# A change to a kernel

A Trainium2 kernel in raw Bass. Each change is traced through the code before it is run; then its result is given, and at the end why.

## The inputs

From the reference program:

~~~python
D_MODEL = 1024
BATCH = 1
SEQ = 128
DEPTH = 2
DEC_BATCH = 1
DEC_SEQ = 256
PAST_LEN = 128
GRID_W = 64
N_EVEN = (DEPTH + 1) // 2
N_ODD = DEPTH // 2
EPS = 1e-6
GLA_HEADS = 4
GLA_DK = 64
GLA_DV = 128
GLA_LOWRANK = 16
GLA_GATE_TEMP = 16.0
GLA_CHUNK = 64
ATT_HEADS = 8
ATT_KV_HEADS = 2
ATT_GROUP = ATT_HEADS // ATT_KV_HEADS
ATT_HD = 64
WINDOW = 128
ATT_BLOCK = 128
ROPE_BASE = 10000.0
ROPE_AXIS_DIMS = ATT_HD // 2
NEG = -1e30
IN_WIDTHS = (GLA_HEADS * GLA_DK, GLA_HEADS * GLA_DK, GLA_HEADS * GLA_DV, GLA_HEADS * GLA_DV,
             ATT_HEADS * ATT_HD, ATT_KV_HEADS * ATT_HD, ATT_KV_HEADS * ATT_HD, 2 * GLA_LOWRANK)
IN_WIDTH = sum(IN_WIDTHS)
IN_SPLITS = tuple(int(v) for v in np.cumsum(IN_WIDTHS)[:-1])
MIX_WIDTH = GLA_HEADS * GLA_DV + ATT_HEADS * ATT_HD
RWKV_HEAD = 64
RWKV_HEADS = D_MODEL // RWKV_HEAD
W_LORA = 64
A_LORA = 64
G_LORA = 128
RWKV_LN_EPS = 64e-5
N_GROUPS = 4
EXP_PER_GROUP = 4
N_EXPERTS = N_GROUPS * EXP_PER_GROUP
TOP_K = 2
~~~

The reference program's inputs, by name, type and shape:

~~~text
x_prompt: float32 [1, 128, 1024]
x_sample: float32 [1, 256, 1024]
c: float32 [1, 1024]
cache_attn_k: float32 [1, 1, 128, 2, 64]
cache_attn_v: float32 [1, 1, 128, 2, 64]
state_gla: float32 [1, 1, 2, 4, 64, 128]
state_rwkv: float32 [1, 1, 2, 16, 64, 64]
c_ctx: float32 [1024]
ada_w: float32 [2, 1024, 6144]
ada_b: float32 [2, 6144]
norm_mix: float32 [2, 1024]
norm_ffn: float32 [2, 1024]
norm_out: float32 [1024]
ev_w_in: float32 [1, 1024, 2336]
ev_w_out: float32 [1, 1024, 1024]
gla_dec_w: float32 [1, 2, 16, 256]
gla_dec_b: float32 [1, 2, 256]
gla_norm: float32 [1, 128]
att_sink: float32 [1, 8]
rw_mu: float32 [1, 6, 1024]
rw_wr: float32 [1, 1024, 1024]
rw_wk: float32 [1, 1024, 1024]
rw_wv: float32 [1, 1024, 1024]
rw_wo: float32 [1, 1024, 1024]
rw_w0: float32 [1, 2, 1024]
rw_w1: float32 [1, 2, 1024, 64]
rw_w2: float32 [1, 2, 64, 1024]
rw_a0: float32 [1, 2, 1024]
rw_a1: float32 [1, 2, 1024, 64]
rw_a2: float32 [1, 2, 64, 1024]
rw_g1: float32 [1, 1024, 128]
rw_g2: float32 [1, 128, 1024]
rw_kk: float32 [1, 1024]
rw_ka: float32 [1, 1024]
rw_rk: float32 [1, 16, 64]
rw_lnx_w: float32 [1, 1024]
rw_lnx_b: float32 [1, 1024]
moe_w_grp: float32 [2, 1024, 4]
moe_b_grp: float32 [2, 4]
moe_w_exp: float32 [2, 1024, 16]
moe_b_exp: float32 [2, 16]
moe_w_gate: float32 [2, 16, 1024, 512]
moe_w_up: float32 [2, 16, 1024, 512]
moe_w_down: float32 [2, 16, 512, 1024]
~~~

## The kernel

This version passes the check below. Parts that the changes do not touch are left out, as marked.

~~~python
from contextlib import ExitStack
import numpy as np
import concourse.bass as bass
from concourse import mybir
F32 = mybir.dt.float32
I32 = mybir.dt.int32
U32 = mybir.dt.uint32
ALU = mybir.AluOpType
ACT = mybir.ActivationFunctionType
AX = mybir.AxisListType.X
P = 128
D = 1024
KC = D // P
# ... lines 14 to 19 left out
HD = 64
CH = 64
NCH = T // CH
# ... lines 23 to 27 left out
CAP = 96
# ... lines 29 to 31 left out
SLOTS = 2 * T
# ... lines 33 to 64 left out
LEVELS = (1, 2, 4, 8, 16, 32)
C_ID = 0
C_ONES = C_ID + P
C_HEADS = C_ONES + P
C_INCL = C_HEADS + P
C_STRICT = C_INCL + 2 * CH
C_LEV = C_STRICT + 2 * CH
# ... lines 72 to 126 left out
    for half in (0, 32):
# ... lines 128 to 139 left out
    def __init__(self, eng, sem, past=None):
        self.eng, self.sem, self.past, self.n, self.at = eng, sem, past, 0, 0
# ... lines 142 to 144 left out
    def inc(self, ins):
        ins.then_inc(self.sem, 1)
        self.n += 1
    def wait(self):
        self.eng.wait_ge(self.sem, self.at + self.n)
        if self.past is not None:
            self.eng.sem_inc(self.past, 1)
    def enter(self, i, per):
        self.start, self.per = self.n, per
        self.at = i * per
# ... lines 155 to 157 left out
        self.at = 0
def build(nc, xT, cst, rcst, vec, sinkr, ckT, cv, zgla, zrwkv, wrt, brt, dec2, wa2, wstream,
          yT, kT_out, vT_out, gla_out, rwkv_out):
    ctx = ExitStack()
    def sb(name, words):
        return ctx.enter_context(nc.sbuf_tensor(name, [P, words], F32))
    def sem(name):
        return ctx.enter_context(nc.semaphore(name))
    def lent(name):
        return nc.alloc_semaphore(name=name)
    with ctx:
# ... lines 169 to 171 left out
        C = sb("consts", C_N)
# ... lines 173 to 177 left out
        ps = ctx.enter_context(nc.psum_tensor("ps", [P, 8 * 512], F32))
# ... lines 179 to 182 left out
        ident = C[:, C_ID:C_ID + P]
        ones = C[:, C_ONES:C_ONES + P]
        heads = C[:, C_HEADS:C_HEADS + P]
        def bank(b, cols=T, at=0):
            return ps[:, b * 512 + at:b * 512 + at + cols]
# ... lines 188 to 223 left out
        def linear(pe, at, chunks, rhs, ready, freed, rhs_wait=None, last_of=2, first=0):
# ... lines 225 to 242 left out
        dve_o, act_o = Order(nc.vector, s_dve), Order(nc.scalar, s_act)
# ... lines 244 to 501 left out
        S = area(at_tmp, 3 * T, b=3, t=T)
# ... lines 503 to 644 left out
        def lanes_at(s):
            return [(a, d, n[s]) for a, (d, n) in enumerate(LANES) if s < len(n)]
        FIRST = (0, 4, 8, 10)
        halves = (slice(0, HD), slice(HD, P))
# ... lines 649 to 902 left out
        def out_block(l, at, src, end, name, done=()):
# ... lines 904 to 941 left out
        def moe_block(l, at, end, squares):
# ... lines 943 to 1021 left out
            rows = nc.dram_tensor(tag + "rows", (SLOTS + CAP + 1, D), F32).ap()
# ... lines 1023 to 1179 left out
            with nc.Block() as block:
# ... lines 1181 to 1188 left out
                def gathered_pe(pe):
# ... lines 1190 to 1196 left out
                    def turn_sorted():
# ... lines 1198 to 1202 left out
                        for g in range(12):
                            b, half = divmod(g, 2)
# ... lines 1205 to 1356 left out
                def gathered_dve(dve):
                    order = Order(dve, s_ord)
# ... lines 1359 to 1513 left out
                def general_dve(dve):
                    order = Order(dve, s_ord)
# ... lines 1516 to 1582 left out
        RT, KT, VT, GG = (area(take(KC * T), KC * T, k=KC, t=T) for _ in range(4))
# ... lines 1584 to 1596 left out
        AR = area(take(2 * U2), 2 * U2, d=2, n=NCH, x=2, i=CH)
        KB = area(take(2 * U2), 2 * U2, d=2, n=NCH, g=2, i=CH)
        assert a_[0] == KC * T
        ATF, PF, ODF = (area(take(U2), U2) for _ in range(3))
        AB, BK = (area(take(2 * U2), 2 * U2, g=2, d=2, n=NCH, i=CH) for _ in range(2))
        OS = area(take(U2), U2, x=2 * NCH, i=CH)
# ... lines 1603 to 1605 left out
        KK, KK2, KKB = (area(take(T), T) for _ in range(3))
        ZF = area(take(2 * HD), 2 * HD, d=2, v=HD)
        E = area(take(2 * NCH * (CH + 1)), 2 * NCH * (CH + 1), d=2, n=NCH, i=CH + 1)
        EW = area(take(4 * NCH), 4 * NCH, b=2, d=2, n=NCH)
        SBM = area(take(2 * CH), 2 * CH, d=2, i=CH)
        NLM = area(take(2 * 32), 2 * 32, d=2, j=32)
# ... lines 1612 to 1620 left out
        AF, DTF, SF, M1F = (spare_ring(U2) for _ in range(4))
        KBE = spare_ring(2 * U2).rearrange("p (x i) -> p x i", i=P)
        DC, DTC = (SF[:, x * T:x * T + T].rearrange("p (d n j) -> p d n j", d=2, j=32) for x in range(2))
        RM = spare_ring(2 * U2).rearrange("p (g d n i) -> p g d n i", g=2, d=2, i=CH)
        RH = spare_ring(4 * HD).rearrange("p (a v) -> p a v", a=4)
        ZV = spare_ring(2 * U2).rearrange("p (g x v) -> p g x v", g=2, v=HD)
        def dt(v):
            return v.rearrange("p (d t) -> p d t", d=2)
        def dn(v):
            return v.rearrange("p (d n i) -> p d n i", d=2, n=NCH)
        def of_pair(v, j):
            return v[:, j, :]
# ... lines 1633 to 1641 left out
        OD = dt(ODF)
        NLEV = len(LEVELS) - 1
        (s_lo, s_sg, s_kd, s_ksq, s_kss, s_kr, s_krr, s_cum, s_ex2, s_op) = (
            sem("rw_" + name) for name in (
# ... lines 1646 to 1655 stand in the diff
        def msk1(at, d):
            return C[:, at + d * CH:at + d * CH + CH].unsqueeze(1).broadcast_to([P, NCH, CH])
# ... lines 1658 to 1665 stand in the diff
            if more < w:
                to.append((more, w, ZF[halves[g]]))
            return to
        def next_state(s, g, a):
            more = len(lanes_at(s + 1))
            return ZV[halves[g], g, FIRST[s + 1] + a] if a < more else ZF[halves[g], a - more]
        def out_pool(pool, b):
            pool.wait_ge(s_rstd, b + 1)
            pool_o(pool.tensor_tensor(OD[:, 0], OD[:, 0], OD[:, 1], ALU.mult))
            pool_o(pool.tensor_scalar(OD[:, 0], OD[:, 0], pair_vec(b, 7), pair_vec(b, 8), ALU.mult, ALU.add))
            pool.wait_ge(s_bon, b + 1)
            pool_o(pool.tensor_tensor(OD[:, 0], OD[:, 0], of_pair(KT, b), ALU.add))
            pool.tensor_tensor(of_pair(OT, b), OD[:, 0], of_pair(GG, b), ALU.mult).then_inc(s_pd, 1)
        def inputs_act(act, j):
            act.activation(KK, of_pair(KT, j), ACT.Copy, scale=pair_vec(j, 4))
            act.activation(KK2, of_pair(KT, j), ACT.Square, scale=pair_vec(j, 4)).then_inc(s_ksq, 1)
        def sigmoids_act(act, j, banks, us):
            for u in us:
                act.wait_ge(s_lo, j * 4 + (u + 1))
                act.activation(dt((LDF, KKAF)[u // 2])[:, u % 2], bank(banks[u]), ACT.Sigmoid,
                               bias=pair_vec(j, u)).then_inc(s_sg, 1)
        def factors_act(act, j):
            act.wait_ge(s_sg, j * 4 + 4)
            act.activation(KDF, KKAF, ACT.Identity, bias=pair_vec(j, 9), scale=pair_vec(j, 5)).then_inc(s_kd, 1)
            act.preload_act_table_set("natural_log_exp_and_others")
        def root_act(act, j, at=SIDE):
            act.wait_ge(s_kss, j + 1)
            act.activation(KK2, bank(at), ACT.Ln, bias=C[:, C_TINY:C_TINY + 1]).then_inc(s_kr, 1)
            act.wait_ge(s_kr, j + 1)
            act.activation(KK2, KK2, ACT.Exp, scale=-0.5).then_inc(s_krr, 1)
        def exps_act(act, j):
            act.wait_ge(s_cum, j + 1)
            for d in range(2):
                act.activation(e_incl(d), dn(BF)[:, d], ACT.Exp, scale=-HALF_DECAY)
            act.activation(LDF, BF, ACT.Exp, scale=HALF_DECAY).then_inc(s_ex2, 1)
# ... lines 1701 to 1713 stand in the diff
            else:
                pool.wait_ge(s_ma, c * 3 + 3)
                pool.wait_ge(s_cc, c + 1)
            for d in range(2):
                pool_o.inc(pool.tensor_tensor(AR[:, d, :, 1, :], e_incl(d), per_chunk(of_pair(RT, j)), ALU.mult))
                pool_o.inc(pool.tensor_tensor(AR[:, d, :, 0, :], e_excl(d), per_chunk(KK), ALU.mult))
                pool_o.inc(pool.tensor_copy(EW[:, j % 2, d], E[:, d, :, CH * (1 - d)]))
            pool_o.wait()
# ... lines 1722 to 1734 stand in the diff
            for d in range(2):
                pool_o.inc(pool.tensor_tensor(KBE[:, NCH * d:NCH * d + NCH], KB[:, d].rearrange("p n g i -> p n (g i)"),
                                              EW[:, j % 2, d].unsqueeze(2).broadcast_to([P, NCH, P]), ALU.mult))
            pool_o.wait()
            pool.sem_inc(s_op2, 1)
        def scan_dve(dve, j, d):
            way = slice(None, None, 1 - 2 * d)
            dve.wait_ge(s_sg, j * 4 + (d + 1))
            ins = dve.tensor_tensor_scan(dt(BF)[:, d, way], C[:, C_KEEP:C_KEEP + T], dt(LDF)[:, d, way], 0.0,
                                         ALU.mult, ALU.add)
            if d:
                ins.then_inc(s_cum, 1)
        def lora_pe(pe, j, u, b):
# ... lines 1748 to 1754 stand in the diff
            MIX = (0, 2, 1, 4, 3, 5)
            @block.gpsimd
            def _(pool):
# ... lines 1758 to 1775 left out
            def _(dve):
# ... lines 1777 to 1782 left out
                for x, mu in enumerate(MIX):
                    if x >= 2:
                        dve.wait_ge(s_pj, done[x])
                    for k in range(KC):
                        if x == 0 and k % 4 == 0:
                            half = slice(k, k + 4)
# ... lines 1789 to 1818 left out
            def _(pe):
# ... lines 1820 to 1848 left out
                pe.wait_ge(s_wa, 16)
                for u in range(4):
                    lora_pe(pe, 0, u, FIRST_BANKS[u])
# ... lines 1852 to 1857 stand in the diff
                values(6)
                values(7)
                pe.wait_ge(s_kr, 1)
# ... lines 1861 to 1864 left out
            def _(act):
# ... lines 1866 to 1874 left out
                for m in range(16):
                    stored(m, (RT, KT)[m // 8][:, m % 8, :], bank(m % 8))
                    if m % 2 == 1:
                        act.sem_inc(w_used, 1)
                stored(16, LH[:, 0, :], bank(0), ACT.Tanh)
                stored(17, LH[:, 1, :], bank(1))
                act.sem_inc(w_used, 1)
# ... lines 1882 to 1889 left out
                for m in range(2, KC):
                    stored(19 + m, VT[:, m, :], bank(m))
                    if m % 2 == 1:
                        act.sem_inc(w_used, 1)
# ... lines 1894 to 1898 left out
                act.sem_inc(w_used, 1)
        (s_si, s_op2, s_ma, s_af, s_raw, s_m1,
         s_cc, s_inv, s_dt, s_ll, s_ls, s_lr, s_mk, s_bo, s_bon, s_rt, s_vr, s_kt, s_bk, s_rh, s_rhs, s_so, s_sv, s_sw, s_st,
         s_zu, s_zd, s_oz, s_ozc, s_out, s_os, s_osum, s_mean, s_cen, s_osq, s_var2, s_vs, s_rstd, s_pd, s_po) = (
            sem("rw_" + name) for name in (
# ... lines 1904 to 1913 left out
        s_po = [s_po, sem("rw_odd_pair_state_out")]
        s_si = [s_si, sem("rw_odd_pair_state_in")]
        with nc.Block() as block:
# ... lines 1917 to 1923 stand in the diff
                    sp.dma_start(rwkv_out[c], ZF).then_inc(s_po[c % 2], 16)
                for b in range(2):
                    sp.wait_ge(s_po[b], 16 * KC // 2)
            def squares_act(act, b):
                act.wait_ge(s_cen, b + 1)
                act.activation(OD[:, 1], OD[:, 0], ACT.Square).then_inc(s_osq, 1)
            def scale_act(act, b):
                act.wait_ge(s_var2, b + 1)
# ... lines 1932 to 1957 stand in the diff
                for x in range(3):
                    act.wait_ge(s_rt, c * 3 + (x + 1))
                    rows = bank(SIDE, 4 * P)[0:HD].rearrange("p (a g k) -> p a g k", g=2, k=HD)
# ... lines 1961 to 1976 stand in the diff
                    w, x = len(ln), FIRST[s]
                    if s:
# ... lines 1979 to 1985 stand in the diff
                        for g in range(2):
                            for a, d, n in ln:
                                last = act.activation(next_state(s, g, a), ZV[halves[g], g, x + a], ACT.Copy,
                                                      scale=EW[halves[g], c % 2, d, n:n + 1])
                        last.then_inc(s_zd, 1)
# ... lines 1991 to 2004 stand in the diff
            def _(pool):
                scaled_pool(pool, 0, None)
                for c in range(KC - 1):
                    prep_pool(pool, c + 1, c - 1 if c else None, c)
                    scaled_pool(pool, c + 1, c)
                out_pool(pool, KC - 2)
                out_pool(pool, KC - 1)
            def mask_dve(dve, c, x, g):
                h = halves[1 - g]
                if (x, g) == (0, 0):
                    dve.wait_ge(s_ma, c * 3 + 3)
                v, at = ((AB, C_STRICT), (RM, C_INCL))[x]
                ins = dve.tensor_tensor(v[h, g], MATS[h, :, :, x, :], msk(at)[h], ALU.mult)
                if (x, g) == (1, 1):
                    ins.then_inc(s_mk, 1)
            def sum_dve(dve, b):
                if b:
                    dve.wait_ge(s_pd, b)
                at = {(d, n): FIRST[s] + a for s in range(4) for a, d, n in lanes_at(s)}
                for n in range(0, NCH, 2):
                    there, back = ((at[d, n], at[d, n + 1]) for d in range(2))
                    one, two = (OS[:, p if q > p else p:(q + 1 if q > p else q - 1 if q else None):q - p]
                                for p, q in (there, back))
                    last = dve.tensor_tensor(per_chunk(OD[:, 0])[:, n:n + 2], one, two, ALU.add)
                last.then_inc(s_osum, 1)
            def centre_dve(dve, b):
# ... lines 2031 to 2126 stand in the diff
                pe.wait_ge(s_bon, b + 1)
                pe.wait_ge(s_osum, b + 1)
                pe.matmul(bank(SIDE), heads, OD[:, 0], start=True, stop=True).then_inc(s_mean, 1)
# ... lines 2130 to 2269 stand in the diff
        moe_block(1, AT_MOE1, N_TILES, squares1)
        s_yk, s_yp = sem("last_rows_ready"), sem("last_rows_normalised")
        with nc.Block() as block:
            BY_VECTOR = 6
# ... lines 2274 to 2283 left out
            def _(act):
# ... lines 2285 to 2287 left out
                act_o.wait()
# ... lines 2289 to 2350 left out
    for l, at in ((0, AT_MOE0), (1, AT_MOE1)):
# ... lines 2352 to 2383 left out
~~~

## The check

Each version is built for the chip and then run in the instruction-level simulator with its race detector on. The run must end, and the outputs must be finite and agree with the reference within bounds. A version can fail by a data race, a semaphore race, a deadlock, NaN or inf, wrong values, a read of memory that it has not written, or a refusal by the build. The simulator fills memory that was never written with NaN and refuses most reads of bytes that still belong to an earlier tile.

## Change 1, to the kernel above

~~~diff
--- before.py
+++ after.py
@@ -1646,10 +1646,12 @@
                 "lora_products_ready", "lora_sigmoids_ready", "key_factors_ready", "kk_squares_ready",
                 "kk_square_sums_ready", "kk_logs_ready", "kk_scale_ready", "log_decay_summed", "decay_exps_ready",
                 "operands_ready"))
+        s_kkb, s_zc = sem("rw_bonus_factors_ready"), sem("rw_zero_states_ready")
         pool_o = Order(nc.gpsimd, s_pool)
         NINV, NLL = 2 * (NLEV + 1), 2 * NLEV
-        LEFT_BANKS, RIGHT_BANKS, SIDE = (3, 7), (4, 5), 6
-        LORA_BANKS, FIRST_BANKS, FIRST_SIDE = (4, 5, 7, SIDE), (3, 4, 5, 6), 0
+        LEFT_BANKS, RIGHT_BANKS, SIDE = (4, 5), (4, 5), 6
+        STATE_BANK, SOLVED_BANK = 3, 7
+        LORA_BANKS, FIRST_BANKS, FIRST_SIDE = (3, 7, 3, 7), (3, 4, 5, 6), 0
         MATS = ps[:, 0:2 * U2].rearrange("p (d n x i) -> p d n x i", d=2, n=NCH, x=2)
         def msk(at):
             return C[:, at:at + 2 * CH].rearrange("p (d i) -> p d i", d=2).unsqueeze(2).broadcast_to([P, 2, NCH, CH])
@@ -1658,8 +1660,8 @@
         halves = (slice(0, HD), slice(HD, P))
         chunks = [(d, n) for d in range(2) for n in range(NCH)]
         by_d = (chunks[:NCH], chunks[NCH:])
-        def lanes_of(b, w, h):
-            return bank(b, w * HD)[h].rearrange("p (a v) -> p a v", v=HD)
+        def lanes_of(b, w, h, at=0):
+            return bank(b, w * HD, at)[h].rearrange("p (a v) -> p a v", v=HD)
         def next_states(s, g):
             w, more = len(lanes_at(s)), len(lanes_at(s + 1))
             to = [(0, more, ZV[halves[g], g, FIRST[s + 1]:FIRST[s + 1] + more])]
@@ -1701,13 +1703,11 @@
         def prep_pool(pool, j, b, c):
             k_ = of_pair(KT, j)
             kb, kkb = (v.unsqueeze(1).broadcast_to([P, 2, T]) for v in (k_, KK))
+            pool.wait_ge(s_krr, j + 1)
+            pool_o(pool.tensor_tensor(KK, KK, KK2, ALU.mult))
             pool.wait_ge(s_kd, j + 1)
             pool_o.inc(pool.tensor_tensor(dt(KDF), dt(KDF), kb, ALU.mult))
-            pool.wait_ge(s_krr, j + 1)
-            pool_o(pool.tensor_tensor(KK, KK, KK2, ALU.mult))
             pool_o.inc(pool.tensor_tensor(dt(KKAF), dt(KKAF), kkb, ALU.mult))
-            if b is not None:
-                out_pool(pool, b)
             pool.wait_ge(s_ex2, j + 1)
             if c is None:
                 pool.wait_ge(s_xm, 6)
@@ -1722,13 +1722,16 @@
             for g, h in enumerate(halves):
                 pool_o.inc(pool.tensor_tensor(KB[h, :, :, g, :], dn(KKAF)[h], dn(LDF)[h], ALU.mult))
                 pool_o.inc(pool.tensor_tensor(KB[h, :, :, 1 - g, :], dn(KDF)[h], dn(LDF)[h], ALU.mult))
-                pool_o.wait()
+            pool_o.wait()
+            pool.sem_inc(s_op, 1)
+            if b is not None:
+                out_pool(pool, b)
             if c is not None:
                 pool.wait_ge(s_bo, c + 1)
             pool_o(pool.tensor_tensor(KKB, dt(KDF)[:, 0], dt(KDF)[:, 1], ALU.add))
             pool_o(pool.tensor_scalar(KKB, KKB, pair_vec(j, 6), None, ALU.mult))
             pool_o(pool.tensor_tensor(KKB, KKB, of_pair(RT, j), ALU.mult))
-            pool.sem_inc(s_op, 1)
+            pool.sem_inc(s_kkb, 1)
         def scaled_pool(pool, j, c):
             if c is not None:
                 pool.wait_ge(s_kt, c * 3 + 3)
@@ -1748,7 +1751,6 @@
             g, d = u // 2, u % 2
             pe.matmul(bank(b), WA2[halves[d], g, j], LH[halves[d], g], start=True, stop=True).then_inc(s_lo, 1)
         def norm_pe(pe, j, at=SIDE):
-            pe.wait_ge(s_sg, j * 4 + 4)
             pe.wait_ge(s_ksq, j + 1)
             pe.matmul(bank(at), heads, KK2, start=True, stop=True).then_inc(s_kss, 1)
         with nc.Block() as block:
@@ -1852,6 +1854,7 @@
                 values(2)
                 pe.wait_ge(s_sg, 1)
                 values(3)
+                pe.wait_ge(s_sg, 4)
                 norm_pe(pe, 0, FIRST_SIDE)
                 values(4)
                 values(5)
@@ -1917,7 +1920,8 @@
             @block.sync
             def _(sp):
                 for c in range(KC):
-                    sp.wait_ge(s_af, c + 1)
+                    if c:
+                        sp.wait_ge(s_out, c * 4)
                     for g, h in enumerate(halves):
                         sp.dma_start(ZV[h, g, 0:2], zrwkv[c][h]).then_inc(s_si[c % 2], 16)
                     sp.wait_ge(s_zu, c * 3 + 2)
@@ -1932,26 +1936,22 @@
                 act.activation(OD[:, 1], bank(SIDE), ACT.Ln, bias=LNE, scale=1.0 / HD).then_inc(s_vs, 1)
                 act.wait_ge(s_vs, b + 1)
                 act.activation(OD[:, 1], OD[:, 1], ACT.Exp, scale=-0.5).then_inc(s_rstd, 1)
-            def matrices_act(act, c, j, b):
-                act.wait_ge(s_op, c + 1)
-                if j is not None:
-                    inputs_act(act, j)
-                    act.preload_act_table_set("sigmoid_and_others")
+            def raw_act(act, c):
                 act.wait_ge(s_af, c + 1)
                 act.activation(dn(ATF), MATS[:, :, :, 0, :], ACT.Copy).then_inc(s_raw, 1)
-                if j is not None:
-                    sigmoids_act(act, j, LORA_BANKS, (0, 1, 2))
+            def inverse_act(act, c, j, b):
+                for g, h in enumerate(halves):
+                    act.activation(AB[h, g], AR[h, :, :, 0, :], ACT.Copy)
+                    last = act.activation(RM[h, g], AR[h, :, :, 1, :], ACT.Copy)
+                    if g == 0 and j is not None:
+                        sigmoids_act(act, j, LORA_BANKS, (0, 1))
+                last.then_inc(s_cc, 1)
                 if b is not None:
                     squares_act(act, b)
                 if j is not None:
-                    sigmoids_act(act, j, LORA_BANKS, (3,))
+                    sigmoids_act(act, j, LORA_BANKS, (2, 3))
+                    act.wait_ge(s_kkb, c + 1)
                     factors_act(act, j)
-                for g, h in enumerate(halves):
-                    act.activation(AB[h, g], AR[h, :, :, 0, :], ACT.Copy)
-                    last = act.activation(RM[h, g], AR[h, :, :, 1, :], ACT.Copy)
-                last.then_inc(s_cc, 1)
-                if j is not None:
-                    root_act(act, j)
                     exps_act(act, j)
                 if b is not None:
                     scale_act(act, b)
@@ -1961,16 +1961,16 @@
                     for g in range(2):
                         last = act.activation(ZV[halves[1 - g], g, 4 * x:4 * x + 4], rows[:, :, g, :], ACT.Copy)
                     last.then_inc(s_vr, 1)
-                for x in range(3):
-                    act.wait_ge(s_kt, c * 3 + (x + 1))
-                    act.activation(BK.rearrange("p g d n i -> p g (d n) i")[:, :, 4 * x:4 * x + 4],
-                                   bank(x, 4 * P).rearrange("p (m g k) -> p g m k", g=2, k=HD), ACT.Copy).then_inc(s_bk, 1)
                 act.wait_ge(s_inv, c * NINV + NINV - 2)
                 for q in range(4):
                     rows, at = slice(32 * q, 32 * q + 32), 32 * (q % 2)
                     last = act.activation(dn(DTF)[rows, :, :, at:at + 32], DTC[rows], ACT.Copy)
                 last.then_inc(s_dt, 1)
-            def steps_act(act, c):
+                for x in range(3):
+                    act.wait_ge(s_kt, c * 3 + (x + 1))
+                    act.activation(BK.rearrange("p g d n i -> p g (d n) i")[:, :, 4 * x:4 * x + 4],
+                                   bank(x, 4 * P).rearrange("p (m g k) -> p g m k", g=2, k=HD), ACT.Copy).then_inc(s_bk, 1)
+            def steps_act(act, c, nx, j):
                 h = halves[0]
                 for s in range(4):
                     ln = lanes_at(s)
@@ -1979,7 +1979,7 @@
                         act.wait_ge(s_zu, c * 3 + s)
                     if s == 0:
                         act.wait_ge(s_si[c % 2], c // 2 * 32 + 32)
-                        act.wait_ge(s_af, c + 1)
+                        act.wait_ge(s_zc, c + 1)
                     if s == 1 and c:
                         act.wait_ge(s_po[(c - 1) % 2], (c + 1) // 2 * 16)
                     if s < 3:
@@ -1991,14 +1991,29 @@
                     act.wait_ge(s_so, c * 4 + (s + 1))
                     if s < 3:
                         act.wait_ge(s_zd, c * 3 + (s + 1))
-                    act.activation(ZV[h, 0, x:x + w], lanes_of(1, w, h), ACT.Copy, scale=-1.0).then_inc(s_sw, 1)
+                    act.activation(ZV[h, 0, x:x + w], lanes_of(SOLVED_BANK, w, h), ACT.Copy, scale=-1.0).then_inc(s_sw, 1)
                     act.wait_ge(s_oz, c * 4 + (s + 1))
-                    act.activation(OS[:, x:x + w], lanes_of(2, w, slice(0, P)), ACT.Copy).then_inc(s_ozc, 1)
+                    act.wait_ge(s_sv, c * 4 + (s + 1))
+                    act.activation(OS[:, x:x + w], lanes_of(SOLVED_BANK, w, slice(0, P), 256), ACT.Copy).then_inc(s_ozc, 1)
+                    if s == 1 and j is not None:
+                        act.wait_ge(s_op, j)
+                        inputs_act(act, j)
+                    if s == 2 and j is not None:
+                        root_act(act, j)
+                if nx is not None:
+                    raw_act(act, nx)
+                if j is not None:
+                    act.preload_act_table_set("sigmoid_and_others")
             @block.scalar
             def _(act):
+                act.wait_ge(s_op, 1)
+                inputs_act(act, 1)
+                raw_act(act, 0)
+                root_act(act, 1)
+                act.preload_act_table_set("sigmoid_and_others")
                 for c in range(KC):
-                    matrices_act(act, c, c + 1 if c + 1 < KC else None, c - 1 if c else None)
-                    steps_act(act, c)
+                    inverse_act(act, c, c + 1 if c + 1 < KC else None, c - 1 if c else None)
+                    steps_act(act, c, c + 1 if c + 1 < KC else None, c + 2 if c + 2 < KC else None)
                 squares_act(act, KC - 1)
                 scale_act(act, KC - 1)
             @block.gpsimd
@@ -2031,96 +2046,126 @@
                 dve.wait_ge(s_mean, b + 1)
                 dve.scalar_tensor_tensor(out=OD[:, 0], in0=bank(SIDE), scalar=-1.0 / HD, in1=OD[:, 0],
                                          op0=ALU.mult, op1=ALU.add).then_inc(s_cen, 1)
-            def matrices_dve(dve, c, j, b):
+            def blocks_dve(dve, c, d):
+                if d == 0:
+                    dve.wait_ge(s_ma, c * 3 + 1)
+                block = dve.tensor_tensor(dn(AF)[:, d], MATS[:, d, :, 0, :],
+                                          SBM[:, d].unsqueeze(1).broadcast_to([P, NCH, CH]), ALU.mult)
+                if d == 0:
+                    dve_o.inc(block)
+                else:
+                    dve_o(block)
+                    dve.sem_inc(s_af, 1)
+            def first_sums_dve(dve, c, d):
+                v = dn(AF)[:, d]
+                if d == 0 and c:
+                    dve.wait_ge(s_dt, c)
+                dve_o(dve.tensor_tensor(DTC[:, d], v[:, :, 0:32], v[:, :, 32:64], ALU.add))
+                dve_o(dve.tensor_tensor(DTC[:, d], DTC[:, d], NLM[:, d].unsqueeze(1).broadcast_to([P, NCH, 32]), ALU.mult))
+            def first_level_dve(dve, d):
                 i32 = C[:, C_I32:C_I32 + 32].unsqueeze(1).broadcast_to([P, NCH, 32])
-                def split(v):
-                    return v.rearrange("p n (b j) -> p n b j", b=2)
-                def twice(v):
-                    return v.unsqueeze(2).broadcast_to([P, NCH, 2, 32])
-                def first_level(d):
-                    v = dn(AF)[:, d]
-                    dve_o(dve.tensor_tensor(DTC[:, d], v[:, :, 0:32], v[:, :, 32:64], ALU.add))
-                    dve_o(dve.tensor_tensor(DTC[:, d], DTC[:, d], NLM[:, d].unsqueeze(1).broadcast_to([P, NCH, 32]), ALU.mult))
-                    dve_o(dve.tensor_tensor(DTC[:, d], DTC[:, d], i32, ALU.add))
-                    dve.transpose(DC[:, d].rearrange("p n j -> p (n j)"),
-                                  DTC[:, d].rearrange("p n j -> p (n j)")).then_inc(s_inv, 1)
-                if b is not None:
-                    sum_dve(dve, b)
-                for g, h in enumerate(halves):
-                    dve_o.inc(dve.memset(ZV[h, g, 2:4], 0.0))
-                dve.wait_ge(s_ma, c * 3 + 1)
-                for d in range(2):
-                    dve_o.inc(dve.tensor_tensor(dn(AF)[:, d], MATS[:, d, :, 0, :],
-                                                SBM[:, d].unsqueeze(1).broadcast_to([P, NCH, CH]), ALU.mult))
-                dve_o.wait()
-                dve.sem_inc(s_af, 1)
-                first_level(0)
-                if b is not None:
-                    centre_dve(dve, b)
-                first_level(1)
-                dve.wait_ge(s_raw, c + 1)
-                dve.tensor_tensor(dn(M1F), MATS[:, :, :, 1, :], msk(C_INCL), ALU.mult).then_inc(s_m1, 1)
+                dve_o(dve.tensor_tensor(DTC[:, d], DTC[:, d], i32, ALU.add))
+                dve.transpose(DC[:, d].rearrange("p n j -> p (n j)"),
+                              DTC[:, d].rearrange("p n j -> p (n j)")).then_inc(s_inv, 1)
+            def left_dve(dve, c, n, d):
+                dve.wait_ge(s_ll, c * NLL + (2 * n - 1 + d))
+                p_ = bank(LEFT_BANKS[d], NCH * 32).rearrange("p (n j) -> p n j", j=32)
+                if n == NLEV:
+                    dve.tensor_copy(dn(PF)[:, d, :, 0:32], p_).then_inc(s_ls, 1)
+                    return
+                mask = msk1(C_LEV + 2 * (n - 1) * CH, d)
+                dve.tensor_tensor(dn(PF)[:, d].rearrange("p n (b j) -> p n b j", b=2),
+                                  p_.unsqueeze(2).broadcast_to([P, NCH, 2, 32]),
+                                  mask.rearrange("p n (b j) -> p n b j", b=2), ALU.mult).then_inc(s_ls, 1)
+            def right_dve(dve, c, n, d):
+                dve.wait_ge(s_lr, c * NLL + (2 * n - 1 + d))
+                if n == NLEV:
+                    for g in range(2):
+                        rows, at = slice(HD * g + 32 * d, HD * g + 32 * d + 32), 32 * (1 - d)
+                        last = dve.tensor_scalar(
+                            dn(DTF)[rows, d, :, at:at + 32],
+                            bank(RIGHT_BANKS[d], NCH * 32)[rows].rearrange("p (n j) -> p n j", j=32),
+                            -1.0, None, ALU.mult)
+                    last.then_inc(s_inv, 1)
+                    return
+                dtc, dc = (v[:, d].rearrange("p n j -> p (n j)") for v in (DTC, DC))
+                dve_o(dve.tensor_tensor(dtc, dtc, bank(RIGHT_BANKS[d], NCH * 32), ALU.subtract))
+                dve.transpose(dc, dtc).then_inc(s_inv, 1)
+            def inverse_dve(dve, c, j, b):
                 for n in range(1, NLEV + 1):
-                    for d in range(2):
-                        dve.wait_ge(s_ll, c * NLL + (2 * n - 1 + d))
-                        mask = msk1(C_LEV + 2 * (n - 1) * CH, d)
-                        if n < NLEV:
-                            p_ = bank(LEFT_BANKS[d], NCH * 32).rearrange("p (n j) -> p n j", j=32)
-                            dve.tensor_tensor(split(dn(PF)[:, d]), twice(p_), split(mask), ALU.mult).then_inc(s_ls, 1)
-                        else:
-                            p_ = bank(LEFT_BANKS[d], NCH * 32).rearrange("p (n j) -> p n j", j=32)
-                            dve.tensor_copy(dn(PF)[:, d, :, 0:32], p_).then_inc(s_ls, 1)
-                    if n == 1 and j is not None:
+                    left_dve(dve, c, n, 0)
+                    left_dve(dve, c, n, 1)
+                    if n == 1:
+                        if b is not None:
+                            sum_dve(dve, b)
+                        for g, h in enumerate(halves):
+                            dve_o.inc(dve.memset(ZV[h, g, 2:4], 0.0))
+                        dve_o.wait()
+                        dve.sem_inc(s_zc, 1)
+                    if n == 2 and j is not None:
                         scan_dve(dve, j, 0)
-                    if n in (2, 3):
-                        mask_dve(dve, c, n - 2, 0)
-                    for d in range(2):
-                        dve.wait_ge(s_lr, c * NLL + (2 * n - 1 + d))
-                        if n == NLEV:
-                            for g in range(2):
-                                rows, at = slice(HD * g + 32 * d, HD * g + 32 * d + 32), 32 * (1 - d)
-                                last = dve.tensor_scalar(
-                                    dn(DTF)[rows, d, :, at:at + 32],
-                                    bank(RIGHT_BANKS[d], NCH * 32)[rows].rearrange("p (n j) -> p n j", j=32),
-                                    -1.0, None, ALU.mult)
-                            last.then_inc(s_inv, 1)
-                            continue
-                        dtc, dc = (v[:, d].rearrange("p n j -> p (n j)") for v in (DTC, DC))
-                        dve_o(dve.tensor_tensor(dtc, dtc, bank(RIGHT_BANKS[d], NCH * 32), ALU.subtract))
-                        dve.transpose(dc, dtc).then_inc(s_inv, 1)
-                    if n == 1 and j is not None:
+                    if n in (3, 4):
+                        mask_dve(dve, c, n - 3, 0)
+                    right_dve(dve, c, n, 0)
+                    right_dve(dve, c, n, 1)
+                    if n == 1:
+                        dve.wait_ge(s_raw, c + 1)
+                        dve.tensor_tensor(dn(M1F), MATS[:, :, :, 1, :], msk(C_INCL), ALU.mult).then_inc(s_m1, 1)
+                        if b is not None:
+                            centre_dve(dve, b)
+                    if n == 2 and j is not None:
                         scan_dve(dve, j, 1)
-                    if n in (2, 3):
-                        mask_dve(dve, c, n - 2, 1)
-            def steps_dve(dve, c):
+                    if n in (3, 4):
+                        mask_dve(dve, c, n - 3, 1)
+            def steps_dve(dve, c, nx):
                 h = halves[1]
                 for s in range(4):
                     w, x = len(lanes_at(s)), FIRST[s]
                     dve.wait_ge(s_rh, c * 4 + (s + 1))
-                    dve.tensor_copy(RH[:, 0:w], lanes_of(0, w, slice(0, P))).then_inc(s_rhs, 1)
+                    dve.tensor_copy(RH[:, 0:w], lanes_of(STATE_BANK, w, slice(0, P))).then_inc(s_rhs, 1)
                     if s == 0:
                         dve.wait_ge(s_bo, c + 1)
                         dve.tensor_tensor(of_pair(KT, c), bank(SIDE), of_pair(VT, c), ALU.mult).then_inc(s_bon, 1)
+                    if nx is not None:
+                        if s == 2:
+                            blocks_dve(dve, nx, 1)
+                        if s == 3:
+                            first_sums_dve(dve, nx, 1)
                     dve.wait_ge(s_so, c * 4 + (s + 1))
                     if s < 3:
                         dve.wait_ge(s_zd, c * 3 + (s + 1))
-                    dve.tensor_scalar(ZV[h, 1, x:x + w], lanes_of(1, w, h), -1.0, None, ALU.mult).then_inc(s_sv, 1)
+                    dve.tensor_scalar(ZV[h, 1, x:x + w], lanes_of(SOLVED_BANK, w, h), -1.0, None, ALU.mult).then_inc(s_sv, 1)
+                    if nx is not None:
+                        if s == 2:
+                            first_sums_dve(dve, nx, 0)
+                        if s == 3:
+                            first_level_dve(dve, 1)
                     if s < 3:
                         dve.wait_ge(s_st, c * 3 + (s + 1))
                         for g in range(2):
                             for a, b, new in next_states(s, g):
-                                last = dve.tensor_tensor(new, new, lanes_of(3, w, halves[g])[:, a:b], ALU.add)
+                                last = dve.tensor_tensor(new, new, lanes_of(STATE_BANK, w, halves[g])[:, a:b], ALU.add)
                         last.then_inc(s_zu, 1)
                     dve.wait_ge(s_out, c * 4 + (s + 1))
                     dve.wait_ge(s_ozc, c * 4 + (s + 1))
-                    dve_o(dve.tensor_tensor(OS[:, x:x + w], OS[:, x:x + w], lanes_of(7, w, slice(0, P)), ALU.add))
+                    dve_o(dve.tensor_tensor(OS[:, x:x + w], OS[:, x:x + w], lanes_of(SOLVED_BANK, w, slice(0, P)), ALU.add))
                     dve.sem_inc(s_os, 1)
+                    if nx is not None:
+                        if s == 1:
+                            blocks_dve(dve, nx, 0)
+                        if s == 2:
+                            first_level_dve(dve, 0)
             @block.vector
             def _(dve):
                 dve_o.inc(dve.memset(DTF, 0.0))
+                for d in range(2):
+                    blocks_dve(dve, 0, d)
+                for d in range(2):
+                    first_sums_dve(dve, 0, d)
+                    first_level_dve(dve, d)
                 for c in range(KC):
-                    matrices_dve(dve, c, c + 1 if c + 1 < KC else None, c - 1 if c else None)
-                    steps_dve(dve, c)
+                    inverse_dve(dve, c, c + 1 if c + 1 < KC else None, c - 1 if c else None)
+                    steps_dve(dve, c, c + 1 if c + 1 < KC else None)
                 sum_dve(dve, KC - 1)
                 centre_dve(dve, KC - 1)
             def mean_pe(pe, b):
@@ -2130,140 +2175,173 @@
             def squares_pe(pe, b):
                 pe.wait_ge(s_osq, b + 1)
                 pe.matmul(bank(SIDE), heads, OD[:, 1], start=True, stop=True).then_inc(s_var2, 1)
-            def side_pe(pe, at, c, j, b):
-                if at == (1, 0) and j is not None:
+            def own_pe(pe, c, y0, y1):
+                for y in range(y0, y1):
+                    d, n = chunks[y]
+                    for g, h in enumerate(halves):
+                        mm = pe.matmul(ps[h, y * P:y * P + P], KB[h, d, n, g], AR[h, d, n], start=True, stop=True)
+                if y1 == 2 * NCH:
+                    mm.then_inc(s_ma, 1)
+            def crossed_pe(pe, c, half):
+                for d, n in by_d[half]:
+                    x = (d * NCH + n) * P
+                    for g, h in enumerate(halves):
+                        mm = pe.matmul(ps[halves[1 - g], x:x + P], KB[h, d, n, 1 - g], AR[h, d, n], start=True, stop=True)
+                mm.then_inc(s_ma, 1)
+            def value_rows_pe(pe, c, x):
+                order = [n for s in range(4) for a, d, n in lanes_at(s)]
+                for y in range(4):
+                    n = order[4 * x + y]
+                    mm = pe.transpose(bank(SIDE, P, P * y)[0:HD], of_pair(VT, c)[:, CH * n:CH * n + CH], ident)
+                mm.then_inc(s_rt, 1)
+            def operand_rows_pe(pe, c, x):
+                for y in range(4):
+                    mm = pe.transpose(bank(x, P, P * y), KBE[:, 4 * x + y], ident)
+                mm.then_inc(s_kt, 1)
+            def each(pe, o, left, right, d):
+                for n in range(NCH):
+                    for h in halves:
+                        mm = pe.matmul(bank(o, 32, 32 * n)[h], dn(left)[h, d, n], right[h, d, n], start=True, stop=True)
+                return mm
+            def left_pe(pe, c, n, d):
+                pe.wait_ge(s_inv, c * NINV + (2 * n - 1 + d))
+                if n < NLEV:
+                    mm = each(pe, LEFT_BANKS[d], AF, DC, d)
+                else:
+                    for m in range(NCH):
+                        for g in range(2):
+                            k, i = HD * g + 32 * d, HD * g + 32 * (1 - d)
+                            mm = pe.matmul(bank(LEFT_BANKS[d], 32, 32 * m)[i:i + 32],
+                                           dn(ATF)[k:k + 32, d, m, 32 * (1 - d):32 * (1 - d) + 32],
+                                           DC[k:k + 32, d, m], start=True, stop=True)
+                mm.then_inc(s_ll, 1)
+            def right_pe(pe, c, n, d):
+                pe.wait_ge(s_ls, c * NLL + (2 * n - 1 + d))
+                if n < NLEV:
+                    mm = each(pe, RIGHT_BANKS[d], PF, DTC, d)
+                else:
+                    for m in range(NCH):
+                        for g in range(2):
+                            k, i = HD * g + 32 * d, HD * g + 32 * (1 - d)
+                            mm = pe.matmul(bank(RIGHT_BANKS[d], 32, 32 * m)[k:k + 32], dn(PF)[i:i + 32, d, m, 0:32],
+                                           DTC[i:i + 32, d, m], start=True, stop=True)
+                mm.then_inc(s_lr, 1)
+            def inverse_pe(pe, c, j, b):
+                if j is not None:
                     if b is not None:
-                        pe.wait_ge(s_cen, b + 1)
-                    lora_pe(pe, j, 3, LORA_BANKS[3])
-                if at in ((1, 2), (2, 1)):
-                    if at == (1, 2):
-                        pe.wait_ge(s_m1, c + 1)
-                    for d, n in by_d[int(at == (2, 1))]:
-                        x = (d * NCH + n) * P
-                        for g, h in enumerate(halves):
-                            mm = pe.matmul(ps[halves[1 - g], x:x + P], KB[h, d, n, 1 - g], AR[h, d, n], start=True, stop=True)
-                    mm.then_inc(s_ma, 1)
-                if at == (1, 3) and j is not None:
-                    norm_pe(pe, j)
-                if at == (2, 3) and b is not None:
+                        pe.wait_ge(s_os, b * 4 + 4)
+                    lora_pe(pe, j, 0, LORA_BANKS[0])
+                    lora_pe(pe, j, 1, LORA_BANKS[1])
+                right_pe(pe, c, 1, 0)
+                right_pe(pe, c, 1, 1)
+                if b is not None:
                     if j is not None:
                         pe.wait_ge(s_kr, j + 1)
+                    mean_pe(pe, b)
+                left_pe(pe, c, 2, 0)
+                pe.wait_ge(s_m1, c + 1)
+                crossed_pe(pe, c, 0)
+                left_pe(pe, c, 2, 1)
+                crossed_pe(pe, c, 1)
+                right_pe(pe, c, 2, 0)
+                if j is not None:
+                    pe.wait_ge(s_sg, j * 4 + 2)
+                    lora_pe(pe, j, 2, LORA_BANKS[2])
+                    lora_pe(pe, j, 3, LORA_BANKS[3])
+                right_pe(pe, c, 2, 1)
+                left_pe(pe, c, 3, 0)
+                if b is not None:
                     squares_pe(pe, b)
-                if at in ((3, 0), (3, 2), (4, 0)):
-                    x = ((3, 0), (3, 2), (4, 0)).index(at)
-                    if x:
-                        pe.wait_ge(s_vr, c * 3 + x)
-                    elif b is not None:
-                        pe.wait_ge(s_vs, b + 1)
-                    else:
-                        pe.wait_ge(s_kr, j + 1)
-                    order = [n for s in range(4) for a, d, n in lanes_at(s)]
-                    for y in range(4):
-                        n = order[4 * x + y]
-                        mm = pe.transpose(bank(SIDE, P, P * y)[0:HD], of_pair(VT, c)[:, CH * n:CH * n + CH], ident)
-                    mm.then_inc(s_rt, 1)
-                if at in ((4, 1), (4, 2), (4, 3)):
-                    x = at[1] - 1
-                    if x == 0:
-                        pe.wait_ge(s_mk, c + 1)
-                        pe.wait_ge(s_op2, c + 1)
-                    for y in range(4):
-                        mm = pe.transpose(bank(x, P, P * y), KBE[:, 4 * x + y], ident)
-                    mm.then_inc(s_kt, 1)
-                if at == (5, 1):
-                    pe.wait_ge(s_vr, c * 3 + 3)
-                    pe.matmul(bank(SIDE), heads, KKB, start=True, stop=True).then_inc(s_bo, 1)
-            def matrices_pe(pe, c, j, b):
-                def each(o, left, right, d):
-                    for n in range(NCH):
-                        for h in halves:
-                            mm = pe.matmul(bank(o, 32, 32 * n)[h], dn(left)[h, d, n], right[h, d, n], start=True, stop=True)
-                    return mm
-                pe.wait_ge(s_op, c + 1)
-                for y, (d, n) in enumerate(chunks):
-                    if y == 8 and b is not None:
-                        pe.wait_ge(s_ozc, b * 4 + 4)
-                    for g, h in enumerate(halves):
-                        mm = pe.matmul(ps[h, y * P:y * P + P], KB[h, d, n, g], AR[h, d, n], start=True, stop=True)
-                mm.then_inc(s_ma, 1)
+                left_pe(pe, c, 3, 1)
+                right_pe(pe, c, 3, 0)
+                right_pe(pe, c, 3, 1)
                 if b is not None:
-                    mean_pe(pe, b)
-                if j is not None:
-                    if b is None:
-                        pe.wait_ge(s_kr, 1)
-                    for u in range(3):
-                        lora_pe(pe, j, u, LORA_BANKS[u])
-                for n in range(1, NLEV + 1):
-                    for d in range(2):
-                        pe.wait_ge(s_inv, c * NINV + (2 * n - 1 + d))
-                        if n == 1 and d == 1 and j is not None:
-                            pe.wait_ge(s_sg, j * 4 + 3)
-                        if n < NLEV:
-                            mm = each(LEFT_BANKS[d], AF, DC, d)
-                        else:
-                            for m in range(NCH):
-                                for g in range(2):
-                                    k, i = HD * g + 32 * d, HD * g + 32 * (1 - d)
-                                    mm = pe.matmul(bank(LEFT_BANKS[d], 32, 32 * m)[i:i + 32],
-                                                   dn(ATF)[k:k + 32, d, m, 32 * (1 - d):32 * (1 - d) + 32],
-                                                   DC[k:k + 32, d, m], start=True, stop=True)
-                        mm.then_inc(s_ll, 1)
-                        side_pe(pe, (n, d), c, j, b)
-                    for d in range(2):
-                        pe.wait_ge(s_ls, c * NLL + (2 * n - 1 + d))
-                        if n == 1 and d == 0 and j is not None:
-                            pe.wait_ge(s_sg, j * 4 + 2)
-                        if n < NLEV:
-                            mm = each(RIGHT_BANKS[d], PF, DTC, d)
-                        else:
-                            for m in range(NCH):
-                                for g in range(2):
-                                    k, i = HD * g + 32 * d, HD * g + 32 * (1 - d)
-                                    mm = pe.matmul(bank(RIGHT_BANKS[d], 32, 32 * m)[k:k + 32], dn(PF)[i:i + 32, d, m, 0:32],
-                                                   DTC[i:i + 32, d, m], start=True, stop=True)
-                        mm.then_inc(s_lr, 1)
-                        side_pe(pe, (n, 2 + d), c, j, b)
-            def steps_pe(pe, c):
+                    pe.wait_ge(s_vs, b + 1)
+                else:
+                    pe.wait_ge(s_kr, j + 1)
+                left_pe(pe, c, 4, 0)
+                value_rows_pe(pe, c, 0)
+                left_pe(pe, c, 4, 1)
+                right_pe(pe, c, 4, 0)
+                pe.wait_ge(s_vr, c * 3 + 1)
+                value_rows_pe(pe, c, 1)
+                right_pe(pe, c, 4, 1)
+                left_pe(pe, c, 5, 0)
+                pe.wait_ge(s_vr, c * 3 + 2)
+                value_rows_pe(pe, c, 2)
+                left_pe(pe, c, 5, 1)
+                pe.wait_ge(s_mk, c + 1)
+                pe.wait_ge(s_op2, c + 1)
+                operand_rows_pe(pe, c, 0)
+                right_pe(pe, c, 5, 0)
+                operand_rows_pe(pe, c, 1)
+                right_pe(pe, c, 5, 1)
+                operand_rows_pe(pe, c, 2)
+                pe.wait_ge(s_vr, c * 3 + 3)
+                pe.wait_ge(s_kkb, c + 1)
+                pe.matmul(bank(SIDE), heads, KKB, start=True, stop=True).then_inc(s_bo, 1)
+            def steps_pe(pe, c, nx, j):
                 pe.wait_ge(s_si[c % 2], c // 2 * 32 + 32)
+                pe.wait_ge(s_zc, c + 1)
                 pe.wait_ge(s_cc, c + 1)
-                pe.wait_ge(s_vr, c * 3 + 3)
-                pe.wait_ge(s_bk, c * 3 + 3)
+                if nx is not None:
+                    pe.wait_ge(s_sg, nx * 4 + 4)
                 dT, m1 = dn(DTF), dn(M1F)
                 for s in range(4):
-                    ln = [(g, h, FIRST[s] + a, a, d, n) for g, h in enumerate(halves) for a, d, n in lanes_at(s)]
+                    ln = [(g, h, FIRST[s] + a, a, d, n) for a, d, n in lanes_at(s) for g, h in enumerate(halves)]
                     if s:
                         pe.wait_ge(s_zu, c * 3 + s)
                     for g, h, x, a, d, n in ln:
-                        mm = pe.matmul(bank(0, HD, HD * a)[h], AB[:, g, d, n], ZV[:, g, x], start=True, stop=True)
+                        mm = pe.matmul(bank(STATE_BANK, HD, HD * a)[h], AB[:, g, d, n], ZV[:, g, x], start=True, stop=True)
                     mm.then_inc(s_rh, 1)
                     if s:
-                        pe.wait_ge(s_ozc, c * 4 + s)
+                        pe.wait_ge(s_os, c * 4 + s)
                     for g, h, x, a, d, n in ln:
-                        mm = pe.matmul(bank(2, CH, CH * a)[h], ZV[:, g, x], RM[:, g, d, n], start=True, stop=True)
+                        mm = pe.matmul(bank(SOLVED_BANK, CH, 256 + CH * a)[h], ZV[:, g, x], RM[:, g, d, n], start=True, stop=True)
                     mm.then_inc(s_oz, 1)
                     if s == 0:
                         pe.wait_ge(s_inv, c * NINV + NINV)
                         pe.wait_ge(s_dt, c + 1)
                     pe.wait_ge(s_rhs, c * 4 + (s + 1))
                     for g, h, x, a, d, n in ln:
-                        mm = pe.matmul(bank(1, HD, HD * a)[h], dT[h, d, n], RH[h, a], start=True, stop=True)
+                        mm = pe.matmul(bank(SOLVED_BANK, HD, HD * a)[h], dT[h, d, n], RH[h, a], start=True, stop=True)
                     mm.then_inc(s_so, 1)
+                    if nx is not None:
+                        if s == 1:
+                            own_pe(pe, nx, NCH, 2 * NCH)
+                        if s == 3:
+                            left_pe(pe, nx, 1, 0)
+                    if s == 2 and j is not None:
+                        pe.wait_ge(s_bon, c + 1)
+                        norm_pe(pe, j)
                     pe.wait_ge(s_sv, c * 4 + (s + 1))
                     pe.wait_ge(s_sw, c * 4 + (s + 1))
+                    if s == 0:
+                        pe.wait_ge(s_bk, c * 3 + 3)
                     if s < 3:
                         for g, h, x, a, d, n in ln:
-                            mm = pe.matmul(bank(3, HD, HD * a)[h], BK[:, g, d, n], ZV[:, g, x], start=True, stop=True)
+                            mm = pe.matmul(bank(STATE_BANK, HD, HD * a)[h], BK[:, g, d, n], ZV[:, g, x], start=True, stop=True)
                         mm.then_inc(s_st, 1)
-                    if s:
-                        pe.wait_ge(s_os, c * 4 + s)
+                    pe.wait_ge(s_ozc, c * 4 + (s + 1))
                     for g, h, x, a, d, n in ln:
-                        mm = pe.matmul(bank(7, CH, CH * a)[h], ZV[h, g, x], m1[h, d, n], start=True, stop=True)
+                        mm = pe.matmul(bank(SOLVED_BANK, CH, CH * a)[h], ZV[h, g, x], m1[h, d, n], start=True, stop=True)
                     mm.then_inc(s_out, 1)
+                    if nx is not None:
+                        if s == 0:
+                            pe.wait_ge(s_op, nx + 1)
+                            own_pe(pe, nx, 0, NCH)
+                        if s == 3:
+                            left_pe(pe, nx, 1, 1)
             @block.tensor
             def _(pe):
+                pe.wait_ge(s_op, 1)
+                own_pe(pe, 0, 0, 2 * NCH)
+                norm_pe(pe, 1)
+                left_pe(pe, 0, 1, 0)
+                left_pe(pe, 0, 1, 1)
                 for c in range(KC):
-                    matrices_pe(pe, c, c + 1 if c + 1 < KC else None, c - 1 if c else None)
-                    steps_pe(pe, c)
+                    inverse_pe(pe, c, c + 1 if c + 1 < KC else None, c - 1 if c else None)
+                    steps_pe(pe, c, c + 1 if c + 1 < KC else None, c + 2 if c + 2 < KC else None)
                 mean_pe(pe, KC - 1)
                 squares_pe(pe, KC - 1)
         squares1 = out_block(1, AT_WO, OT, AT_MOE1 + RING, "mixer1_out")
~~~

### Trace

1. Hunks in order, with T=384, NCH=6, U2=768, NLEV=5, NINV=12, NLL=10 (12 lanes, `FIRST = (0, 4, 8, 10)`, `g in range(12)`).
 - New `s_kkb`, `s_zc`. LEFT and RIGHT banks both become (4,5); STATE 3, SOLVED 7, LORA (3,7,3,7).
 - `lanes_of` gains an offset.
 - `prep_pool`: KK first, one wait after KB, `s_op` earlier, `out_pool` later, `s_kkb` last.
 - `norm_pe` loses its `s_sg` wait; the first block gets it back as `s_sg` 4.
 - SP: ZV load waits `s_out` 4c instead of `s_af`.
 - ACT: split into `raw_act`, `inverse_act` and `steps_act`, with inputs and root for c+2 inside the steps.
 - DVE and PE: level 1 of pair c+1 moves into the steps of c; PE also moves the own products there.

2. Do left and right collide in one bank? `right_pe` n,d waits `s_ls` 10c+2n-1+d, incremented by the DVE instruction that read the bank. `left_pe` n+1 waits `s_inv` 12c+2n+1+d. Increments: `first_level` gives 1,2; right n=1 gives 3,4; n=4 gives 9,10; n=5 gives 11,12. Left 5,0 waits 9, which is right 4,0's transpose, behind the bank read. Left 1,0 of the next pair waits 12(c+1)+1, past the final 12. The n=5 PF copy reads all rows, but each was written by right 4. Closed.

3. Level 1 order. PE at s=3 waits `first_level_dve(0)`, issued by DVE at the end of s=2 after `s_out` 4c+3, which PE gave at s=2. Left 1,1 follows `out` at s=3 and waits `first_level_dve(1)`, which DVE issues before its own `s_out` wait. No cycle. `DTC` is overwritten after `dve.wait_ge(s_dt, c)` with argument nx, so ACT's reads are over. AF's last PE read is left 4; DVE has waited `s_lr` for level 5.

4. MATS in banks 0-2. `own_pe(nx,0,6)` writes banks 0-1 at s=0, after `s_bk` 3c+3, ACT's last read of them. The mask reads ended before `s_mk`, waited ahead of the operand transposes. `own_pe(nx,6,12)` alone gives `s_ma` 3nx+1; `blocks_dve(nx,0)` waits it. Is `blocks_dve(nx,1)` unwaited? It comes later on DVE, and that increment covered both halves. `raw_act` waits `s_af`, M1F waits `s_raw`, crossed products wait `s_m1`. Reads of ACT and DVE never overlap.

5. Bank 7 within a step: `oz` goes to columns 256..511, `so` and `out` to 0..255. ACT and DVE read `so` together, ACT on partitions 0-63 and DVE on 64-127; the Trainium skill's PSUM page says different quadrants of one bank do not collide. ACT's full-height `oz` copy waits `s_sv`. `out` waits `s_ozc`; DVE's final add waits both `s_out` and `s_ozc`; the next `oz` waits `s_os`. `so` can follow `oz` with no wait on it: 64-row tiles behind full-height ones are a change of tiling mode, and the PSUM page's row-tile collision is between row tiles of one tiling mode. Every matmul is start=True, stop=True, so cleared bits harm nothing.

6. Bank 3: RH copy before `s_rhs`, `st` after `s_sv`/`s_sw`, next `rh` after `s_zu`. LoRA 0,1 wait `s_os` 4b+4; LoRA 2,3 wait `s_sg` 4j+2; steps wait `s_sg` 4nx+4. At c=7 there is no LoRA; bank 7's first write is still behind `s_ls`, which DVE gives after the steps of 6.

7. SIDE: `bo` read before `s_bon`; norm for c+2 waits `s_bon` c+1; mean waits `s_kr` for c+1 and `s_bon`; centre, squares and `s_vs` precede the value transposes. At c=0 the wait is `s_kr` 2, from `root_act(1)`. At c=7 j is None, b=6, so `s_vs` is used. Closed.

8. Early `s_op`: can ACT overwrite an operand of the late KKB? KKB reads KDF and RT. Sigmoids 2,3 write KKAF, not KDF; `factors_act` follows `act.wait_ge(s_kkb, c + 1)`. KK and KK2 for c+2 are written after `s_op` c+2, once prep c+1 used them. LDF for c+1 is written after `s_op` c+1, waited in steps c-1 (at c=0, the opening wait). The next KKB write waits `s_bo`, and `bo` waits `s_kkb`. KKAF and KDF products are waited before KB reads them; the removed inner wait separated independent writes.

9. Does Pool stall the chain? Prep c+1 needs `s_krr` c+2 (root in steps c-1, or the opening one), `s_kd`, `s_ex2`, `s_ma` 3c+3 and `s_cc` c+1, all from inverse c. PE needs `s_op` c+2 at s=0 and ACT at s=1; neither feeds that prep. The tail needs `s_rstd` c, given in inverse c, then `s_bo` c+1. `sum_dve(c-1)` waits `s_pd` c-1, reached in prep c. Last: sum 7 waits `s_pd` 7, from `out_pool(6)`, whose `s_rstd` 7 comes in inverse 7.

10. Inverse order: DVE sum precedes right 1; PE issues right 1 before mean, so DVE advances. Exps wait `s_cum` from level 2; PE waits `s_vs` only after right 3. ACT's DTF copy waits 12c+10, supplied before left 5; BK follows. PE demands BK only after `so` at s=0, and that needs `s_dt`, already issued. No cycle.

11. ZV: the load for c waits all PE reads of c-1; lanes 2:4 are zeroed after DVE's last `s_out`, and `s_zc` follows a completed memset. PE and ACT both wait `s_si` and `s_zc`. For c=0 the load starts at once in the new block; AF and DTF, in the same ring, are also written at its start. ZF output keeps its parity waits.

12. AB and RM are rewritten after ACT waited `s_oz` 4c+4, behind every `rh` and `oz`. EW[(c+1)%2] is rewritten after `s_cc` c+1, past the steps of c-1. OS of b is summed before ACT refills it: `s_cen` lies between. Table sets: sigmoid is preloaded in every step with j, up to c=5, serving inverse 6.

13. Two semaphores are added; the total cannot be formed from the printed lines. The first block's calls of the helpers are partly hidden, and nothing printed contradicts them. The riskiest access is the full-height `oz` read in bank 7 beside DVE's half read; `act.wait_ge(s_sv, ...)` closes it. No fault found; the forecast is a pass.

Verdict before the run: it passes the check (chance of passing: 83 in 100).

### Result

The version passed the check. It also gave the right result on a Trainium2 chip.

## Why change 1 passed

A near version failed with a data race:

~~~text
PsumBankConflict: PSUM bank conflict (core 0): Activation READ(ps) and the earlier DVE READ(ps) both use PSUM bank 7, partitions 64-95, and nothing orders them: the earlier instruction is DVE instruction #683 and engine Activation is only synchronized with DVE instructions through #681.
[cut]
~~~

From that version to this one:

~~~diff
--- before.py
+++ after.py
@@ -1994,4 +1994,5 @@
                     act.activation(ZV[h, 0, x:x + w], lanes_of(SOLVED_BANK, w, h), ACT.Copy, scale=-1.0).then_inc(s_sw, 1)
                     act.wait_ge(s_oz, c * 4 + (s + 1))
+                    act.wait_ge(s_sv, c * 4 + (s + 1))
                     act.activation(OS[:, x:x + w], lanes_of(SOLVED_BANK, w, slice(0, P), 256), ACT.Copy).then_inc(s_ozc, 1)
                     if s == 1 and j is not None:
~~~

The weakest place is bank 7, which now holds the solved rows in columns 0 to 255 and the `oz` rows from column 256. In each step DVE reads `lanes_of(SOLVED_BANK, w, h)` with `h = halves[1]`, partitions 64-127, while ACT reads partitions 0-63 of the same bank. Those quadrants differ, so that pair is allowed. ACT then copies `lanes_of(SOLVED_BANK, w, slice(0, P), 256)` at full height. `s_oz` only says that PE has written those rows; it says nothing about DVE's read.

The added `act.wait_ge(s_sv, c * 4 + (s + 1))` waits for the increment attached to DVE's read. Without it the near version stopped on "PSUM bank 7, partitions 64-95", an Activation read against DVE instruction #683, with ACT ordered only through #681. That the earlier read is the `s_sv` one is likely, since the message names no source line; the one-line difference fits it.

In the other direction DVE's final add waits `s_ozc`, and PE overwrites the solved columns for `out` only after `s_ozc`.

The rule is in the Trainium skill's PSUM page: two engines may not use one bank in one 32-partition quadrant together, read against read and disjoint columns included. The message enforces the same rule. The version with the wait also gave the right result on the chip.

The trace in hindsight. The forecast was right. Step 5 decided it: it set the halves of ACT and DVE apart by quadrant, then closed the full-height copy with the `s_sv` wait, and step 13 named that access as the riskiest. The near run confirms both the hazard and the line. The counts recompute: 12 increments of `s_inv` and 10 of `s_ll` per pair, `s_dt` waited as nx, and `s_op` c+2 at s=0. Step 13 left the semaphore total and the partly hidden first block open; the pass settles them for this build. Step 11 relies on the semantics of left-out ring helpers only for where ZV, AF and DTF lie.

To carry over. When a change packs two results into one PSUM bank, check every read that spans more quadrants than the one before it: disjoint columns do not help, and a wait on the producing matmul does not order it after another engine's read of that bank unless PE had waited for that read before the matmul.
